# A change to a kernel

A Trainium2 kernel in raw Bass. Each change is traced through the code before it is run; then its result is given, and at the end why.

## The inputs

From the reference program:

~~~python
D_MODEL = 1024
BATCH = 1
SEQ = 512
DEPTH = 2
PLE_DIM = 256
MLA_HEADS = 8
MLA_NOPE = 64
MLA_ROPE = 32
MLA_V = 64
MLA_QK = MLA_NOPE + MLA_ROPE
MLA_Q_LORA = 384
MLA_KV_LORA = 128
ROPE_THETA = 10000.0
Q_BLOCK = 128
FNET_GROUPS = 4
GQA_Q_HEADS = 8
GQA_KV_HEADS = 2
GQA_GROUP = GQA_Q_HEADS // GQA_KV_HEADS
GQA_HEAD_DIM = 64
WINDOW = 128
WIN_BLOCK = 128
FFN_DIM = -(-8 * D_MODEL // (3 * 256)) * 256
RMS_EPS = 1e-6
IN_SPLITS = (MLA_Q_LORA, MLA_KV_LORA, MLA_ROPE,
             GQA_Q_HEADS * GQA_HEAD_DIM, GQA_KV_HEADS * GQA_HEAD_DIM, GQA_KV_HEADS * GQA_HEAD_DIM,
             D_MODEL, D_MODEL, D_MODEL)
IN_COLS = sum(IN_SPLITS)
HEAD_DIM = 64
A_HEADS = 8
B_HEADS = 4
DILATED_CONFIGS = ((128, 1), (512, 4), (2048, 16))
MAX_WINDOW = 2048
A_WIDTH = A_HEADS * HEAD_DIM
B_QK_WIDTH = B_HEADS * 2 * HEAD_DIM
B_V_WIDTH = B_HEADS * 2 * HEAD_DIM
ATTN_IN = 3 * A_WIDTH + 2 * B_QK_WIDTH + B_V_WIDTH
ATTN_OUT = A_WIDTH + B_V_WIDTH
LRU_WIDTH = D_MODEL
def setup_inputs(seed=0):
    out = dict(first_inputs(seed))
    for name, value in second_inputs(seed + 1).items():
        if name != "x":
            out[name + "_2"] = value
    return out
def setup_inputs(seed=0):
    import zlib
    import numpy as np
    out = dict(_drawn_inputs(seed))
    spreads = {}
    factors = {'mla_q_norm': 4.023,
     'gqa_sink': 5.316,
     'attn_norm_2': 6.695,
     'a_q_norm_2': 8.0,
     'a_k_norm_2': 8.0,
     'b_q_norm_2': 8.0,
     'b_k_norm_2': 8.0,
     'b_sub_norm_2': 8.0,
     'b_lam_q1_2': 7.848,
     'b_lam_k1_2': 8.0,
     'rec_norm_2': 8.0,
     'rec_conv_b_2': 5.307,
     'rec_gate_a_b_2': 58.297,
     'rec_gate_x_b_2': 56.971,
     'ffn_norm_2': 5.825,
     'ffn_conv_b_2': 8.0}
    for name, (base, spread) in spreads.items():
        noise = np.random.default_rng([zlib.crc32(name.encode()), seed]).standard_normal(out[name].shape)
        drawn = base * np.exp(spread * noise) if base else spread * noise
        out[name] = __import__('jax').numpy.asarray(drawn.astype(out[name].dtype))
    for name, factor in factors.items():
        out[name] = (out[name] * factor).astype(out[name].dtype)
    return out
~~~

## The kernel

This version passes the check below. Parts that the changes do not touch are left out, as marked.

~~~python
from contextlib import ExitStack
import numpy as np
import concourse.bass as bass
from concourse import mybir
P = 128
SEQ = 512
ST = SEQ // P
DM = 1024
DT = DM // P
LAYERS = 2
FFN1 = 2816
FT1 = FFN1 // P
FFN2 = 3 * DM
FT2 = FFN2 // P
MLA_H, MLA_QK, MLA_NOPE, MLA_ROPE, MLA_V = 8, 96, 64, 32, 64
# ... lines 16 to 32 left out
EPS = 1e-6
# ... lines 34 to 49 left out
AHEAD = 3
# ... lines 51 to 60 left out
    at, n = {}, 0
# ... lines 62 to 71 left out
    for name, tiles in names:
        at[name] = n
# ... lines 74 to 76 left out
def unit_list():
# ... lines 78 to 81 left out
    def gates_and_branch(name, l, rows, gate, tiles=range(DT)):
# ... lines 83 to 85 left out
    for l in range(LAYERS):
# ... lines 87 to 100 left out
        for n in range(FT1):
            product("w_ffn_gate", l, DM, n * P)
            product("w_ffn_up", l, DM, n * P)
# ... lines 104 to 106 left out
        for n in range(DT):
            product("w_ple_gate", l, DM, n * P)
    def conv_ffn(l):
        for n in range(FT2):
            product("ffn_w_up_2", l, DM, n * P)
            product("ffn_w_up_2", l, DM, FFN2 + n * P)
        for n in range(DT):
            product("ffn_w_down_2", l, FFN2, n * P)
    for c in (0, 1, 3, 4, 2, 5):
        for k in range(0, DM, 2 * P):
            u.append(("attn_w_in_2", 0, k, 2 * P, c * SEQ, SEQ))
    for n in range(DT):
        product("attn_w_out_2", 0, DM, n * P)
    conv_ffn(0)
    for half in range(2):
        for n in [*range(DT + 4 * half, DT + 4 * half + 4), half]:
            product("rec_w_in_2", 0, DM, n * P)
        u.append(("rec_gate_a_w_2 rec_gate_x_w_2", 0, half * 4, 0, 0, 0))
    for n in range(2, DT):
        product("rec_w_in_2", 0, DM, n * P)
    for n in range(DT):
        product("rec_w_out_2", 0, DM, n * P)
    conv_ffn(1)
    return u
UNITS = unit_list()
NU = len(UNITS)
FOLD_UNITS = [n for n, unit in enumerate(UNITS) if unit[0] == "w_branch_b mirrored"]
FOLDS = {n: f for f, n in enumerate(FOLD_UNITS)}
HOSTS = ("fourier_branch", "branch_mla")
# ... lines 136 to 142 stand in the diff
        self.src, self.dst, self.gain, self.n, self.stat = src, dst, gain, n, stat
        self.y, self.gy, self.t, self.made, self.kt = y, gy, t, made, kt
        self.first, self.last, self.op, self.mode, self.heads, self.comps = first, last, op, mode, heads, comps
        self.out, self.l, self.proj, self.rope, self.qk, self.att = out, l, proj, rope, qk, att
# ... lines 147 to 153 stand in the diff
        return self.u0 + r * self.units + j
    def bank(self, k):
        if self.kind in HOSTS:
            k %= BANKS - 1
        return (self.t0 + k) % BANKS
    def use(self, k, r=0):
        if self.kind in HOSTS:
            n = BANKS - 1
            return (self.t0 + k % n) // BANKS + k // n
        return (self.t0 + k) // BANKS + r * (self.tiles // BANKS)
# ... lines 164 to 168 left out
def plan():
    steps, count = [], {}
    at = [0, 0]
    def add(kind, reps=1, units=0, tiles=0, per=(), **opt):
        st = Stage(kind, reps, units, tiles, dict(per), u0=at[0], t0=at[1], base=dict(count), **opt)
        at[0] += reps * units
        at[1] += reps * tiles
        for k, v in st.per.items():
# ... lines 177 to 189 stand in the diff
    def operand(src, dst, gain, n, stat, y=None, gy=None, t=0, made=None, ahead=None):
        per = {"operand_hi_ready": n, "operand_ready": n}
        if stat:
            per |= {"square_ready": n, "sum_cleared": 1, "square_added": n}
        if y:
            per |= {"update_ready": n, "residual_updated": n, "residual_kept": n}
        return add("operand", per=per, src=src, dst=dst, gain=gain, n=n, stat=stat, y=y, gy=gy, t=t, made=made,
                   ahead={k: early(v) if v >= AHEAD else v for k, v in (ahead or {}).items()})
    def need(kt):
        return count["operand_ready"] - kt
    def need_hi(kt):
        return count["operand_hi_ready"] - kt
    def branch(kt, src, first, last, op=None, norms=(), reps=4, t=0):
        op, per = need(kt) if op is None else op, {"gate_ready": 2} | ({} if first else {"product_ready": 2})
        if last:
            per |= {"operand_hi_ready": 2, "operand_ready": 2}
        return add("branch", reps, 4, 4, per, kt=kt, src=src, first=first, last=last, op=op, norm=norms, t=t)
    def out_y(src, kt, y, op=None):
        n, op = -(-kt // BLOCKS), need(kt) if op is None else op
        add("zero", per={"sum_cleared": 1})
        return add("out_y", 2, 4 * n, 4, {"square_ready": 4, "square_added": 4}, kt=kt, src=src, y=y, op=op, put_off=True)
    def residual(src, kt, gain):
        n, op = -(-kt // BLOCKS), need(kt)
        per = {}
        if gain:
            add("zero", per={"sum_cleared": 1})
            per = {"operand_hi_ready": 4, "operand_ready": 4, "square_ready": 4, "square_added": 4}
# ... lines 217 to 221 left out
        per = {k: n for k in ("scores_ready", "exp_ready")}
# ... lines 223 to 231 left out
        host.att = add("carried", per=per, mode=mode, heads=groups, out=out, **opt)
    tables = add("tables1", per={"table_stepped": 16, "table_looked_up": 9})
    start = add("init", per={"dft_hi_ready": 1, "dft_lo_ready": 1})
    for l in range(LAYERS):
# ... lines 236 to 241 left out
        pr = add("proj", units=11, tiles=12, per={"keys_copied": 4, "values_turned": 1}, op=op, norm=n, made=start if l == 0 else None)
# ... lines 243 to 245 left out
        cq = add("cq_norms", per={"cq_square_ready": QT + 1, "cq_square_added": QT - 1, "cq_summed": 1, "cq_mean_ready": 2, "cq_factors_ready": 1, "cq_spread": 2, "cq_rows_ready": 2}, proj=pr)
        fb = add("fourier_branch", units=2 * DT, tiles=4 * DT, per={"weights_folded": 2 * DT, "gate_ready": DT, "unfolded": DT, "product_ready": DT}, made=f)
        attention("gqa", GQA_H // 2, "OC", l=l, proj=pr, made=fb)
        fb.tables = tables
        need_oc = need(GQA_H // 2)
# ... lines 251 to 253 left out
        need_cq = need(QT + 1)
        fb.proj = branch(GQA_H // 2, "OC", False, False, need_oc, reps=1)
        fb.proj.begun = True
        rp = add("rope", tiles=1, per={"rope_rotated": 1, "cos_applied": 1, "rope_added": 1, "rope_keys_doubled": 1, "rope_keys_spread": 1}, proj=pr)
        heads = add("mla_heads", units=5, tiles=16, per={"part_multiplied": 4 + 7, "rope_scaled": 1}, op=need_cq, made=cq)
        bm = add("branch_mla", units=2 * (DT - 2), tiles=16, per={"gate_ready": DT - 2, "product_ready": DT - 2}, kt=GQA_H // 2, src="OC", op=need_oc, t=2)
        attention("mla", MLA_H // 2, "OA", l=l, rope=rp, made=bm)
        bm.att.qk, heads.att = heads, bm.att
        branch(MLA_H // 2, "OA", False, True)
        op = need(DT)
        load = add("ple_load", per={"ple_loaded": 16}, l=l, op=op)
        rows = add("ple_in", per={"operand_hi_ready": 2, "operand_ready": 2}, made=load)
        need_rows = need(2)
        out_y("MG", DT, "YH", op).rows = rows
        second = add("ple_first", units=1, tiles=4, per={"ple_projected": 3}, op=need_rows, t=4, put_off=True)
        second.norm = norm("Y", DM, "woven")
        operand("X", "H", f"norm_ffn_pre{l}", DT, True, y="YH", gy=f"norm_mix_post{l}", ahead={3: 3})
        op, op_hi = need(DT), need_hi(DT)
        n = norm("X", DM, "inner", ahead=4)
        if l == LAYERS - 1:
            tables2 = add("tables2_load", per={"tables_loaded": 32})
        add("swiglu", FT1 // 2, 4, 4, {"gate_ready": 2, "product_ready": 2, "operand_hi_ready": 2, "operand_ready": 2}, op=op, norm=n).op_hi = op_hi
        op = need(FT1)
        if l == LAYERS - 1:
            add("tables2", per={"tables_stepped": 7, "table_exps_ready": 2, "decay_abs_ready": 1, "decay_stepped": LP_STEPS + 1}, made=tables2)
        out_y("F1", FT1, "YH", op)
        first = add("ple_first", units=1, tiles=4, per={"ple_projected": 3}, op=need_rows, put_off=True)
        first.norm = norm("Y", DM, "woven")
# ... lines 282 to 290 stand in the diff
    add("qkv", 4, 4, 4, {"rows_multiplied": ST - 1}, op=op, norm=n).op_hi = op_hi
    v = add("qkv", 1, 8, 8, {"rows_multiplied": 2 * (ST - 1), "qk_square_ready": 16, "qk_square_summed": 16, "qk_factors_stepped": 3, "qk_normed": 16}, n=8, op=op)
    qk = add("qk_norm", per={"qk_turned": 16, "placed_by_act": 8, "placed_by_dve": 8}, made=v)
    v.qk = qk
    diff = attention("banded", DIL_H // 2 + DIFF_H, "O2", l=0, qk=qk)
    v.att = diff
    sub = add("sub_norm", att=diff, per={"out_square_ready": 4, "out_squares_summed": 1, "out_mean_ready": 1, "out_factors_ready": 1, "out_factors_spread": 4, "out_scaled": 4, "operand_hi_ready": 4, "operand_ready": 4}, ahead=early(3))
    sub.res = residual("O2", DT, "ffn_norm_20")
    sub.res.halves = True
    def conv_ffn(l, gain):
        op = need(DT)
        n = norm("X", DM, "inner", ahead=3)
        add("zero_u", per={"zeros_set": 1}, taps=3)
        add("conv_ffn", FT2 // 2, 4, 4, {"conv_begun": 4, "conv_tap_added": 8, "gate_ready": 2, "product_ready": 2, "operand_hi_ready": 2, "operand_ready": 2}, l=l, op=op, norm=n)
# ... lines 305 to 307 left out
    op = need(DT)
    n = norm("X", DM, "inner", ahead=3)
    add("zero_u", per={"zeros_set": 1}, taps=4)
    add("recurrent", units=2 + 2 * DT, tiles=4 * DT,
        per={"conv_begun": DT, "conv_tap_added": 3 * DT, "part_multiplied": 14, "gate_ready": DT, "decay_ready": DT, "tanh_ready": DT, "decay_squared": DT, "decay_rest_ready": DT, "root_ready": DT,
             "gated_input_ready": DT, "scan_input_ready": DT, "scan_done": DT, "product_ready": DT, "operand_hi_ready": 2 * DT, "operand_ready": 2 * DT},
        op=op, norm=n)
    residual("RO", DT, "ffn_norm_21").late = True
# ... lines 316 to 320 left out
def build(nc, wall, wnyq, xin, pin, posi, posc, cols, consts, gmask, dft, dftc, dil, lamv, out_):
    with ExitStack() as ctx:
# ... lines 323 to 342 left out
        SG = place("SG", [P, 4, SEQ])
        SQ, TM = place("SQ", [P, 2, SEQ]), place("TM", [P, 2, SEQ])
        ACC = place("ACC", [P, SEQ])
        RBX = place("RBX", [P, SEQ])
        CONST, ONES = place("CONST", [P, P + MLA_QK + 1]), place("ONES", [P, 1])
        IDENT, ROT, INVF = CONST[:, 0:P], CONST[:, P:P + MLA_QK], CONST[:, P + MLA_QK:P + MLA_QK + 1]
        NEGH, VAR = place("NEGH", [P, 16]), place("VAR", [P, 16])
# ... lines 350 to 370 left out
        def work(name, shape, at, dt=F32):
# ... lines 372 to 376 left out
        DFT, PG = work("DFT", [P, 2, 2, 2, HF], 28), work("PG", [P, 2, 2, FGROUPS, FGROUP], 37)
# ... lines 378 to 396 left out
        YP = work("YP", [P, DT, SEQ], 16)
# ... lines 398 to 414 left out
        ps = [ctx.enter_context(nc.psum_tensor(f"ps{b}", [P, SEQ], F32)) for b in range(8)]
        turn_ps, stat_ps = ps[6:8], ps[7]
# ... lines 417 to 422 left out
        bank_free = [sem(f"bank_free{b}") for b in range(BANKS)]
# ... lines 424 to 428 left out
        S = {}
# ... lines 430 to 433 left out
        for st in STEPS:
            for name in st.per:
                sig(name)
        def repeat(e, st, body, peel=0):
# ... lines 438 to 476 left out
        def probs_at(st, q, c=None):
# ... lines 478 to 522 left out
        def ple_at(n):
            return YP[:, n, :] if n < 4 else PLE2[n - 4][:, :]
# ... lines 525 to 559 left out
        def _(pe):
# ... lines 561 to 565 left out
            def three(out_, w_at, x_hi, x_lo, first, last):
                pe.matmul(out_, WHI[w_at], x_hi, start=first, stop=False)
                pe.matmul(out_, WHI[w_at], x_lo, start=False, stop=False)
                return pe.matmul(out_, WLO[w_at], x_hi, start=False, stop=last)
            def tile(st, j, k, r, src, kt, k0=0, ready=None, start=True, stop=True):
# ... lines 571 to 575 left out
                for i in range(kt):
                    if ready is not None:
                        pe.wait_ge(S["operand_ready"], ready + k0 + i + 1)
                    mm = three(ps[st.bank(k)][:, :], (slice(None), s, slice(i * P, i * P + P)), hi[:, k0 + i, :],
                               lo[:, k0 + i, :], start and i == 0, stop and i == kt - 1)
                mm.then_inc(unit_used, 1)
            def norm(st):
                norm_sum(st)
                norm_spread(st)
            def norm_sum(st):
                if st.at("factor_rows_ready", 0) > 0:
                    pe.wait_ge(S["factor_rows_ready"], st.at("factor_rows_ready", 0))
# ... lines 588 to 593 stand in the diff
                    return
                pe.wait_ge(S["factors_ready"], st.at("factors_ready", 1))
                for s in range(ST):
                    mm = pe.transpose(stat_ps[:, s * P:(s + 1) * P], RC[st.rb][:, s:s + 1].to_broadcast([P, P]), IDENT[:, :])
                mm.then_inc(S["factors_spread"], 1)
# ... lines 599 to 601 left out
            def fourier(st):
                for pair_ in range(2):
                    for s in range(ST):
# ... lines 605 to 608 left out
                        at = slice(s * P, (s + 1) * P)
# ... lines 610 to 709 left out
            def proj(st):
# ... lines 711 to 752 left out
            def rope(st):
# ... lines 754 to 758 left out
            def score_operands(st, g, c, t):
                a, b = spans(st.mode, t)
                at, ks, rows = slice(t * P, (t + 1) * P), slice(a * P, b * P), half(c)
# ... lines 762 to 773 left out
            def attention_ready(st):
                pe.wait_ge(S["factor_rows_ready"], st.at("factor_rows_ready", 0))
                if st.mode == "gqa":
                    pe.wait_ge(bank_free[st.proj.bank(11)], st.proj.use(11) + 1)
                    pe.wait_ge(bank_free[st.proj.bank(7)], st.proj.use(7) + 1)
                    pe.wait_ge(S["keys_copied"], st.proj.at("keys_copied", 4))
                if st.mode == "mla":
                    pe.wait_ge(S["rope_keys_spread"], st.rope.at("rope_keys_spread", 1))
# ... lines 782 to 897 left out
            def late_tile(st, j):
                last = st.kt - 1
# ... lines 900 to 906 left out
                part(st, j, j, pair[st.src], last, False, True).then_inc(unit_used, 1)
# ... lines 908 to 1103 left out
            def ple(st):
# ... lines 1105 to 1136 left out
        def _(act):
# ... lines 1138 to 1141 left out
            def split_of(st, j, r=0):
                n = st.unit(j) + AHEAD
                s = n % SLOTS
                if isinstance(r, int) and (n + r * st.units >= NU or n + r * st.units in EARLY):
                    return
                if isinstance(r, int) and n + r * st.units in FOLDS:
                    f = FOLDS[n + r * st.units]
                    act.wait_ge(S["weights_folded"], 2 * f + 2)
                    act.activation(WHI[:, s, :], WF[:, f % FOLDED, :], ACT.Copy).then_inc(wt_hi, 1)
                    return
                act.wait_ge(raw[s], 16 * (n // SLOTS + 1) + r * (16 * (st.units // SLOTS)) if st.units % SLOTS == 0
                            else 16 * (n // SLOTS + 1))
                act.activation(WHI[:, s, :], WRAW[:, s, :], ACT.Copy).then_inc(wt_hi, 1)
            def square(st, src, i, r=0, done="square_ready", slot=None):
                if st.at("square_added", i - 1) > 0:
                    act.wait_ge(S["square_added"], st.at("square_added", i - 1, r))
# ... lines 1158 to 1214 left out
            def norm(st):
                if st.ahead is not None:
                    split_early(st.ahead)
                if st.where != "inner":
                    return
                act.wait_ge(S["factors_spread"], st.at("factors_spread", 1))
                act.activation(RB[st.rb][:, :], stat_ps[:, :], ACT.Copy).then_inc(S["factor_rows_ready"], 1)
# ... lines 1222 to 1271 left out
            def cq_square(st, i):
                act.wait_ge(bank_free[st.proj.bank(i)], st.proj.use(i) + 1)
# ... lines 1274 to 1277 left out
                act.activation(dst, CQ[:, i, :], ACT.Square).then_inc(S["cq_square_ready"], 1)
# ... lines 1279 to 1307 left out
            def branch(st):
                def body(r):
                    for j in range(4):
                        if j % 2 == 0:
                            act.wait_ge(bank_free[st.bank(j)], st.use(j, r) + 1)
                            act.activation(SG[:, j // 2, :], SG[:, j // 2, :], ACT.Sigmoid).then_inc(S["gate_ready"], 1)
                        elif st.last:
                            act.wait_ge(S["product_ready"], st.at("product_ready", 1 + j // 2, r))
# ... lines 1316 to 1319 left out
            def proj(st):
# ... lines 1321 to 1333 left out
            def score_hi(st, n):
                p, h = n // 4, 2 * (n // 4) + n % 2
                k = h if n % 4 < 2 else key_tile(h // 2)
                if n == 0:
                    act.wait_ge(S["rope_keys_spread"], st.rope.at("rope_keys_spread", 1))
                if n == 6:
                    act.wait_ge(bank_free[st.qk.bank(key_tile(3))], st.qk.use(key_tile(3)) + 1)
                act.wait_ge(bank_free[st.qk.bank(k)], st.qk.use(k) + 1)
# ... lines 1342 to 1365 left out
            def rope(st):
# ... lines 1367 to 1382 left out
            def turned_copies(st, q):
# ... lines 1384 to 1389 left out
                for n in range(m, m + (1 if st.mode == "banded" else maps)):
                    act.wait_ge(S["probs_turned"], st.at("probs_turned", n + 1))
                    act.activation(turned_at(st, n)[:, 0:(b - a) * P], turn_ps[n % 2][:, 0:(b - a) * P], ACT.Copy).then_inc(S["turned_copied"], 1)
# ... lines 1393 to 1405 left out
            def out_y(st):
                n = st.units // 4
                def body(r):
                    if st.rows is not None and r == 1:
                        ple_in(st.rows)
                    for j in range(st.units):
                        k = j // n
                        act.wait_ge(unit_used, st.unit(j if j % n == n - 1 else j - 1, r) + 1)
                        if j % n == n - 1:
                            act.wait_ge(S["square_added"], st.at("square_added", k - 1, r))
                            act.activation(SQ[:, k % 2, :], ps[st.bank(k)][:, :], ACT.Square).then_inc(S["square_ready"], 1)
# ... lines 1417 to 1419 left out
            def residual(st):
                n = st.units // 4
                def body(r):
                    for j in range(st.units):
                        k = j // n
                        if j % n == n - 1 and st.gain:
                            act.wait_ge(bank_free[st.bank(k)], st.use(k, r) + 1)
                            act.wait_ge(S["square_added"], st.at("square_added", k - 1, r))
                            t = r * 4 + k
                            act.activation(tile_of(t, HH), tile_of(t, X), ACT.Copy, scale=col(st.gain, t)).then_inc(S["operand_hi_ready"], 1)
                            act.activation(SQ[:, k % 2, :], tile_of(t, X), ACT.Square).then_inc(S["square_ready"], 1)
# ... lines 1431 to 1433 left out
                        if j % n == n - 1 and STEPS[-1].made is st:
# ... lines 1435 to 1437 left out
            def swiglu(st):
                def body(r):
                    first = isinstance(r, int) and r == 0
                    if first:
                        split_of(st, 2, r)
                    for j in range(4):
                        if j % 2 == 0:
                            act.wait_ge(bank_free[st.bank(j)], st.use(j, r) + 1)
                            act.activation(SG[:, j // 2, :], SG[:, j // 2, :], ACT.Silu).then_inc(S["gate_ready"], 1)
                        else:
                            act.wait_ge(S["product_ready"], st.at("product_ready", 1 + j // 2, r))
                            act.activation(tile_of(r * 2 + j // 2, F1H), TM[:, j // 2, :], ACT.Copy).then_inc(S["operand_hi_ready"], 1)
                        if not (first and j == 2):
                            split_of(st, j, r)
# ... lines 1452 to 1459 left out
            def ple_first(st):
                split_of(st, 0)
                for m in range(4):
                    if m == 3:
                        act.wait_ge(unit_used, st.unit(0) + 1)
                    else:
                        act.wait_ge(S["ple_projected"], st.at("ple_projected", m + 1))
                    act.activation(ple_at(st.t + m), ps[st.bank(m)][:, :], ACT.Copy).then_inc(bank_free[st.bank(m)], 1)
            def ple(st):
                def gate(n):
# ... lines 1470 to 1481 stand in the diff
                for n in range(DT):
                    gate(n)
            def tables2_load(st):
                act.dma_start(DIL[:, :, :], dil).then_inc(S["tables_loaded"], 16)
                act.dma_start(LAMV[:, :, :], lamv.broadcast_to([P, 4 * HD]).rearrange("p (a c) -> p a c", a=4)).then_inc(S["tables_loaded"], 16)
# ... lines 1487 to 1491 left out
            def qkv(st):
# ... lines 1493 to 1503 left out
                def squares(*ns):
                    for n in range(*ns):
# ... lines 1506 to 1508 left out
                        act.activation(SQ[:, n % 2, :], QKV[:, n % 4, c0:c0 + SEQ], ACT.Square).then_inc(S["qk_square_ready"], 1)
                def body(r):
                    if isinstance(r, int) and r == 0 and st.norm is not None:
                        split_of(st, 1)
                        split_of(st, 2)
                        act.wait_ge(S["factors_ready"], st.norm.at("factors_ready", 1))
                        copies(0, r)
                        split_of(st, 3)
# ... lines 1517 to 1551 left out
            def sub_norm(st):
                for h in range(DIFF_H):
                    act.wait_ge(S["group_copied"], st.att.at("group_copied", h + 1))
                    act.activation(PT2[:, h, :], UB[:, h, :], ACT.Square).then_inc(S["out_square_ready"], 1)
# ... lines 1556 to 1559 left out
            def conv_tail(st, k, r, w, bias, taps):
                act.wait_ge(bank_free[st.bank(k)], st.use(k, r) + 1)
                act.activation(conv_ps[k][:, :], U[:, k, taps - 1:taps - 1 + SEQ], ACT.Identity, scale=w, bias=bias).then_inc(S["conv_begun"], 1)
            def conv_ffn(st):
                def body(r):
                    for j in range(4):
# ... lines 1566 to 1568 left out
                        if j % 2 == 0:
                            act.wait_ge(S["conv_tap_added"], st.at("conv_tap_added", 2 * j + 2, r))
                            act.activation(SG[:, j, :], conv_ps[j][:, :], ACT.Gelu_apprx_tanh).then_inc(S["gate_ready"], 1)
                        else:
                            act.wait_ge(S["product_ready"], st.at("product_ready", 1 + j // 2, r))
                            act.activation(tile_of(r * 2 + j // 2, F2H), SG[:, j, :], ACT.Copy).then_inc(S["operand_hi_ready"], 1)
                repeat(act, st, body, 1)
            def recurrent(st):
# ... lines 1577 to 1594 left out
                def decay(n):
# ... lines 1596 to 1605 left out
                    act.activation(SQ[:, n % 2, :], DECAY[:, n, :], ACT.Square).then_inc(S["decay_squared"], 1)
# ... lines 1607 to 1614 left out
                def out_hi(n):
                    act.wait_ge(S["product_ready"], st.at("product_ready", n + 1))
# ... lines 1617 to 1666 left out
            does = dict(init=init, operand=operand, norm=norm, fourier=fourier, fourier_branch=fourier_branch, branch=branch, branch_mla=branch_mla, proj=proj, mla_heads=mla_heads,
                        rope=rope, attention=attention, out_y=out_y, residual=residual, swiglu=swiglu, ple_load=ple_load, ple_first=ple_first,
                        ple=ple, tables2_load=tables2_load, tables2=tables2, qkv=qkv, sub_norm=sub_norm, conv_ffn=conv_ffn,
# ... lines 1670 to 1674 left out
        def _(dve):
            def init(st):
                dve.memset(ONES[:, :], 1.0).then_inc(cst, 1)
# ... lines 1678 to 1714 left out
            def operand(st):
# ... lines 1716 to 1719 left out
                for i in range(st.n + 1):
                    if st.y and i < st.n:
                        now = update_ps[i % 3][:, :]
                        if i > 2:
                            dve.wait_ge(S["residual_kept"], st.at("residual_kept", i - 2))
                        dve.scalar_tensor_tensor(now, source[st.y][:, i, :], col(st.gy, i), stat_ps[:, :], ALU.mult, ALU.mult).then_inc(S["update_ready"], 1)
                        dve.wait_ge(S["update_ready"], st.at("update_ready", i + 1))
                        dve.tensor_tensor(now, X[:, i, :], now, ALU.add).then_inc(S["residual_updated"], 1)
# ... lines 1728 to 1739 left out
                if first_of(st):
                    dve.wait_ge(ld, 16)
                    dve.memset(ACC[:, :], 0.0).then_inc(S["sum_cleared"], 1)
                    for i in range(st.n):
# ... lines 1744 to 1749 stand in the diff
                dve.tensor_scalar(VAR[:, 0:ST], stat_ps[:, 0:ST], 1.0 / st.width, EPS, ALU.mult, ALU.add).then_inc(S["mean_square_ready"], 1)
            def zero(st):
                dve.memset(ACC[:, :], 0.0).then_inc(S["sum_cleared"], 1)
            def add_square(st, k, r, slot):
                dve.wait_ge(S["square_added"], st.at("square_added", k, r))
                dve.wait_ge(S["sum_cleared"], st.at("sum_cleared", 1 if first_of(st) else 0))
                dve.tensor_tensor(ACC[:, :], ACC[:, :], SQ[:, slot, :], ALU.add).then_inc(S["square_added"], 1)
            def remainder(st, dst, src, k, r, gain=None):
                hi, lo = dst
                dve.wait_ge(S["operand_hi_ready"], st.at("operand_hi_ready", k, r))
                if gain is None:
# ... lines 1761 to 1775 left out
            def fourier(st):
                for k in range(2 * ST):
# ... lines 1778 to 1782 left out
                    groups = slice(2 * pair_, 2 * pair_ + 2)
                    late, early_ = ps[st.bank(k)][:, :].rearrange("p (g n) -> p g n", g=2), PG[:, 1, s - 2, groups, :]
                    dve.scalar_tensor_tensor(PG[:, 0, s - 2, groups, :], late, RC["X"][:, s:s + 1], early_, ALU.mult, ALU.add)\
                       .then_inc(S["tokens_folded"], 1)
                    dve.scalar_tensor_tensor(early_, late, RC["X"][:, s:s + 1], early_, ALU.mult, ALU.subtract).then_inc(bank_free[st.bank(k)], 1)
# ... lines 1788 to 1799 left out
            def fourier_branch(st):
# ... lines 1801 to 1803 left out
                for q in range(att.heads * ST + DEPTH + 1):
# ... lines 1805 to 1810 left out
                    if 1 <= n <= DT and not odd:
# ... lines 1812 to 1814 left out
                        dve.scalar_tensor_tensor(MG[:, n - 1, :], GT[:, :], 1.0, MG[:, n - 1, :], ALU.add, ALU.mult).then_inc(S["product_ready"], 1)
# ... lines 1816 to 1820 left out
                    if n < DT and not odd:
                        fold_of(st, 2 * n)
                        dve.wait_ge(unit_used, st.unit(2 * n) + 1)
                        if n:
                            dve.wait_ge(S["product_ready"], st.at("product_ready", n))
# ... lines 1826 to 1847 left out
            def branch_mla(st):
                att = st.att
                dve.wait_ge(S["factor_rows_ready"], st.at("factor_rows_ready", 0))
                for q in range(att.heads * ST + DEPTH + 1):
# ... lines 1852 to 1861 left out
                    if part_ == 0 and r:
                        t = r - 1 + st.t
                        dve.wait_ge(bank_free[st.bank(2 * r - 1)], st.use(2 * r - 1) + 1)
                        dve.scalar_tensor_tensor(MG[:, t, :], TM[:, 0, :], 0.5, MG[:, t, :], ALU.mult, ALU.add).then_inc(S["product_ready"], 1)
# ... lines 1866 to 1868 left out
                    if r < DT - 2 and part_ == 2:
                        dve.wait_ge(unit_used, st.unit(2 * r + 1) + 1)
                        dve.wait_ge(S["gate_ready"], st.at("gate_ready", r + 1))
                        if r:
                            dve.wait_ge(S["product_ready"], st.at("product_ready", r))
# ... lines 1874 to 1876 left out
            def scaled(st, k, r, dst, src=None, rb=None, const=None):
                src = ps[st.bank(k)][:, :] if src is None else src
                rb = RBX[:, :] if rb is None else rb
# ... lines 1880 to 1884 left out
            def branch(st):
                dve.wait_ge(S["factor_rows_ready"], st.at("factor_rows_ready", 0))
                def body(r):
                    for j in range(4):
# ... lines 1889 to 1896 left out
                        dve.tensor_tensor(tile_of(t, MG), tile_of(t, MG), TM[:, j // 2, :], ALU.add).then_inc(S["product_ready"], 1)
# ... lines 1898 to 1900 left out
            def proj(st):
# ... lines 1902 to 1954 left out
            def rope(st):
# ... lines 1956 to 2008 left out
            def maps_joined(st, q):
# ... lines 2010 to 2012 left out
                first, second = (probs_at(st, q, c)[:, 0:(b - a) * P] for c in range(2))
                dve.wait_ge(S["probs_weighted"], st.at("probs_weighted", n + 1))
                dve.scalar_tensor_tensor(first, second, RS[:, s:s + 1], first, ALU.mult, ALU.add).then_inc(S["maps_joined"], 1)
            def second_copy(st, q):
# ... lines 2017 to 2021 left out
                dve.tensor_copy(turned_at(st, 2 * q + 1)[:, 0:(b - a) * P], turn_ps[1][:, 0:(b - a) * P]).then_inc(S["second_copied"], 1)
# ... lines 2023 to 2046 left out
            def out_y(st):
                n = st.units // 4
                def body(r):
                    if st.rows is not None and r == 1:
                        ple_in(st.rows)
                    for k in range(4):
                        dve.wait_ge(S["square_ready"], st.at("square_ready", k + 1, r))
                        add_square(st, k, r, k % 2)
                repeat(dve, st, body, 1)
            def residual(st):
                n = st.units // 4
                def body(r):
                    for k in range(4):
# ... lines 2060 to 2062 left out
                        if st.gain:
                            remainder(st, (tile_of(t, HH), tile_of(t, HL)), tile_of(t, X), k + 1, r, col(st.gain, t))
                            dve.wait_ge(S["square_ready"], st.at("square_ready", k + 1, r))
                            add_square(st, k, r, k % 2)
                repeat(dve, st, body)
            def swiglu(st):
                dve.wait_ge(S["factor_rows_ready"], st.at("factor_rows_ready", 0))
                def body(r):
                    for j in range(4):
                        k = j // 2
                        dve.wait_ge(unit_used, st.unit(j, r) + 1)
                        if j % 2 == 0:
                            scaled(st, j, r, SG[:, k, :])
# ... lines 2076 to 2079 left out
                        dve.tensor_tensor(TM[:, k, :], TM[:, k, :], SG[:, k, :], ALU.mult).then_inc(S["product_ready"], 1)
# ... lines 2081 to 2083 left out
                for t in range(2):
                    dve.wait_ge(S["operand_hi_ready"], st.at("operand_hi_ready", t + 1))
                    dve.tensor_tensor(POL[:, t, :], PT_IN[:, t, :], POH[:, t, :].bitcast(F32), ALU.subtract).then_inc(S["operand_ready"], 1)
            def ple(st):
                def add_to_sum(n):
# ... lines 2089 to 2097 stand in the diff
                dve.wait_ge(S["tables_loaded"], st.made.at("tables_loaded", 32))
                for m in range(2):
                    dve.tensor_tensor_reduce(LAMV[:, 2 * m, :], LAMV[:, 2 * m, :], LAMV[:, 2 * m + 1, :], 1.0, 0.0, ALU.mult,
                                             ALU.add, LT[:, m:m + 1]).then_inc(S["tables_stepped"], 1)
                dve.wait_ge(S["table_exps_ready"], st.at("table_exps_ready", 1))
# ... lines 2103 to 2134 left out
            def qkv(st):
# ... lines 2136 to 2142 left out
                dve.tensor_scalar(VQ[:, :], VQ[:, :], 1.0 / HD, EPS, ALU.mult, ALU.add).then_inc(S["qk_factors_stepped"], 1)
# ... lines 2144 to 2158 left out
            def sub_norm(st):
                dve.wait_ge(S["out_squares_summed"], st.at("out_squares_summed", 1))
                dve.tensor_scalar(VAR[:, :], stat_ps[:, 0:DIFF_H * ST], 1.0 / P, EPS, ALU.mult, ALU.add).then_inc(S["out_mean_ready"], 1)
# ... lines 2162 to 2178 left out
            def conv_ffn(st):
                dve.wait_ge(S["factor_rows_ready"], st.at("factor_rows_ready", 0))
                dve.wait_ge(S["zeros_set"], st.at("zeros_set", 0))
                def body(r):
                    for j in range(4):
# ... lines 2184 to 2188 left out
                        if j % 2:
                            dve.wait_ge(S["conv_tap_added"], st.at("conv_tap_added", 2 * j + 2, r))
                            dve.wait_ge(S["gate_ready"], st.at("gate_ready", 1 + j // 2, r))
                            dve.tensor_tensor(SG[:, j, :], conv_ps[j][:, :], SG[:, j - 1, :], ALU.mult).then_inc(S["product_ready"], 1)
                            remainder(st, (tile_of(t, F2H), tile_of(t, F2L)), SG[:, j, :], 1 + j // 2, r)
                repeat(dve, st, body)
            def recurrent(st):
# ... lines 2196 to 2218 left out
                def rest(n):
                    dve.wait_ge(S["tanh_ready"], st.at("tanh_ready", n + 1))
                    dve.wait_ge(S["decay_squared"], st.at("decay_squared", n + 1))
                    dve.scalar_tensor_tensor(RT[:, n, :], SQ[:, n % 2, :], 1.0, RT[:, n, :], ALU.add, ALU.mult).then_inc(S["decay_rest_ready"], 1)
# ... lines 2223 to 2228 left out
                def product(n):
                    dve.wait_ge(S["scan_done"], st.at("scan_done", n + 1))
                    dve.wait_ge(S["gate_ready"], st.at("gate_ready", n + 1))
                    dve.tensor_tensor(gate_at(n), gate_at(n), RT[:, n, :], ALU.mult).then_inc(S["product_ready"], 1)
# ... lines 2233 to 2292 left out
            does = dict(init=init, operand=operand, norm=norm, zero=zero, fourier=fourier, fourier_branch=fourier_branch, branch=branch, branch_mla=branch_mla, proj=proj,
                        mla_heads=mla_heads, rope=rope, attention=attention, out_y=out_y, residual=residual, swiglu=swiglu,
                        ple=ple, tables2=tables2, qkv=qkv, qk_norm=qk_norm, sub_norm=sub_norm, zero_u=zero_u,
# ... lines 2296 to 2300 left out
        def _(pool):
# ... lines 2302 to 2321 left out
            def units(st):
# ... lines 2323 to 2330 left out
                last = st.u0 + st.reps * st.units + AHEAD >= NU
                repeat(pool, st, body, st.reps if last or st.put_off else 1)
            def operand(st):
# ... lines 2334 to 2337 left out
                for i in range(st.n):
                    if st.stat and not first_of(st):
                        pool.wait_ge(S["square_ready"], st.at("square_ready", i + 1))
                        if i:
                            pool.wait_ge(S["square_added"], st.at("square_added", i))
                        pool.tensor_tensor(ACC[:, :], ACC[:, :], SQ[:, i % 2, :], ALU.add).then_inc(S["square_added"], 1)
                    if i in st.ahead and st.ahead[i]:
                        remainder_early(st.ahead[i])
            def norm(st):
                pool.wait_ge(S["mean_square_ready"], st.at("mean_square_ready", 1))
                pool.tensor_tensor(RC[st.rb][:, 0:ST], VAR[:, 0:ST], NEGH[:, 0:ST], ALU.pow).then_inc(S["factors_ready"], 1)
                if st.where in ("now", "woven"):
                    for late in STEPS[max([0] + [k for k in range(STEPS.index(st)) if STEPS[k].where in ("now", "woven")]):STEPS.index(st)]:
                        if late.put_off:
                            remainder_of(late, late.units - 1, late.reps - 1)
                if st.ahead is not None:
                    remainder_early(st.ahead)
# ... lines 2355 to 2390 left out
            def fourier_branch(st):
# ... lines 2392 to 2396 left out
                for q in range(att.heads * ST + 1):
# ... lines 2398 to 2401 left out
                    if q in (3, 4):
# ... lines 2403 to 2405 left out
                        pool.tensor_tensor(ACC[:, :], ACC[:, :], SQ[:, q - 3, :], ALU.add).then_inc(S["cq_square_added"], 1)
# ... lines 2407 to 2409 left out
                pool.tensor_tensor(RC["Q"][:, 0:2 * ST], VAR[:, 0:2 * ST], NEGH[:, 0:2 * ST], ALU.pow).then_inc(S["cq_factors_ready"], 1)
# ... lines 2411 to 2432 left out
            def sub_norm(st):
                pool.wait_ge(S["out_mean_ready"], st.at("out_mean_ready", 1))
                pool.tensor_tensor(RC["Y"][:, :], VAR[:, :], NEGH[:, :], ALU.pow).then_inc(S["out_factors_ready"], 1)
# ... lines 2436 to 2444 left out
    for n, (name, layer, r0, rows, c0, cols) in enumerate(UNITS):
# ... lines 2446 to 2524 left out
~~~

## The check

Each version is built for the chip and then run in the instruction-level simulator with its race detector on. The run must end, and the outputs must be finite and agree with the reference within bounds. A version can fail by a data race, a semaphore race, a deadlock, NaN or inf, wrong values, a read of memory that it has not written, or a refusal by the build. The simulator fills memory that was never written with NaN and refuses most reads of bytes that still belong to an earlier tile.

## Change 1, to the kernel above

~~~diff
--- before.py
+++ after.py
@@ -136,7 +136,7 @@
 class Stage:
     def __init__(self, kind, reps, units, tiles, per, *, u0, t0, base, rb=None, width=0, where=None, src=None, dst=None,
                  gain=None, n=0, stat=False, y=None, gy=None, t=0, made=None, kt=0, first=False, last=False, op=0, mode=None,
-                 heads=0, comps=1, out=None, l=0, proj=None, rope=None, qk=None, att=None, norm=None, taps=0, ahead=None, put_off=False):
+                 heads=0, comps=1, out=None, l=0, proj=None, rope=None, qk=None, att=None, norm=None, taps=0, ahead=None, put_off=False, last_square=None):
         self.kind, self.reps, self.units, self.tiles, self.per = kind, reps, units, tiles, per
         self.u0, self.t0, self.base = u0, t0, base
         self.rb, self.width, self.where = rb, width, where
@@ -147,7 +147,7 @@
         self.norm, self.taps, self.ahead, self.put_off = norm, taps, ahead, put_off
         self.late = False
         self.tables, self.halves, self.begun, self.cq, self.op_hi = None, False, False, None, 0
-        self.rows, self.second = None, None
+        self.rows, self.second, self.last_square = None, None, last_square
     def at(self, signal, k, r=0):
         return self.base.get(signal, 0) + r * self.per.get(signal, 0) + k
     def unit(self, j, r=0):
@@ -177,13 +177,15 @@
             count[k] = count.get(k, 0) + reps * v
         steps.append(st)
         return st
-    def norm(rb, width, where="now", ahead=None):
+    def norm(rb, width, where="now", ahead=None, last=None):
         per = {k: 1 for k in ("norm_summed", "mean_square_ready", "factors_ready")}
         if where != "columns":
             per |= {"factors_spread": 1}
         if where == "inner":
             per |= {"factor_rows_ready": 1}
-        return add("norm", per=per, rb=rb, width=width, where=where, ahead=None if ahead is None else early(ahead))
+        if last is not None:
+            per |= {"others_summed": 1, "others_ready": 1}
+        return add("norm", per=per, rb=rb, width=width, where=where, ahead=None if ahead is None else early(ahead), last_square=last)
     def early(k):
         EARLY.add(at[0] + k)
         return at[0] + k
@@ -282,9 +284,9 @@
         operand("X", "H", None, DT, False, y="YH", gy=f"norm_ffn_post{l}", ahead={3: 3})
         add("zero", per={"sum_cleared": 1})
         op_hi = need_hi(DT)
-        ple = add("ple", units=DT, tiles=DT, per={"product_ready": DT, "square_ready": DT, "square_added": DT}, op=need(DT), made=first, put_off=True)
+        ple = add("ple", units=DT, tiles=DT, per={"product_ready": DT, "square_ready": DT, "square_added": DT - 1, "gate_half_ready": 1, "product_half_ready": 1, "square_half_ready": 1}, op=need(DT), made=first, put_off=True)
         ple.op_hi, ple.second = op_hi, second
-        norm("Y", DM)
+        norm("Y", DM, last=ple)
     operand("X", "H", "attn_norm_20", DT, True, y="YP", gy=f"norm_ple{LAYERS - 1}", ahead={3: 3, 7: 4})
     op, op_hi = need(DT), need_hi(DT)
     n = norm("X", DM, "columns")
@@ -588,6 +590,14 @@
                 pe.wait_ge(S["square_added"], st.at("square_added", 0))
                 for s in range(ST):
                     mm = pe.matmul(stat_ps[:, s:s + 1], ACC[:, s * P:(s + 1) * P], ONES[:, 0:1], start=True, stop=True)
+                if st.last_square is not None:
+                    mm.then_inc(S["others_summed"], 1)
+                    for s in range(ST):
+                        if s == 0:
+                            pe.wait_ge(S["square_half_ready"], st.last_square.at("square_half_ready", 1))
+                        if s == ST // 2:
+                            pe.wait_ge(S["square_ready"], st.last_square.at("square_ready", DT))
+                        mm = pe.matmul(stat_ps[:, ST + s:ST + s + 1], SQ[:, 1, s * P:(s + 1) * P], ONES[:, 0:1], start=True, stop=True)
                 mm.then_inc(S["norm_summed"], 1)
             def norm_spread(st):
                 if st.where == "columns":
@@ -1470,12 +1480,22 @@
                     act.wait_ge(unit_used, st.unit(n) + 1)
                     if n >= 4:
                         act.wait_ge(S["product_ready"], st.at("product_ready", n - 3))
+                    if n == DT - 1:
+                        last_gate(n)
+                        split_of(st, n)
+                        return
                     act.activation(SG[:, n % 4, :], ps[st.bank(n)][:, :], ACT.Sigmoid).then_inc(bank_free[st.bank(n)], 1)
-                    if n == DT - 1:
-                        product_square(n)
                     split_of(st, n)
-                    if n < DT - 1:
-                        product_square(n)
+                    product_square(n)
+                def last_gate(n):
+                    early_, late = slice(0, SEQ // 2), slice(SEQ // 2, SEQ)
+                    act.activation(SG[:, n % 4, early_], ps[st.bank(n)][:, early_], ACT.Sigmoid).then_inc(S["gate_half_ready"], 1)
+                    act.activation(SG[:, n % 4, late], ps[st.bank(n)][:, late], ACT.Sigmoid).then_inc(bank_free[st.bank(n)], 1)
+                    act.wait_ge(S["square_added"], st.at("square_added", n - 1))
+                    act.wait_ge(S["product_half_ready"], st.at("product_half_ready", 1))
+                    act.activation(SQ[:, n % 2, early_], YP[:, n, early_], ACT.Square).then_inc(S["square_half_ready"], 1)
+                    act.wait_ge(S["product_ready"], st.at("product_ready", n + 1))
+                    act.activation(SQ[:, n % 2, late], YP[:, n, late], ACT.Square).then_inc(S["square_ready"], 1)
                 def product_square(n):
                     act.wait_ge(S["product_ready"], st.at("product_ready", n + 1))
                     square(st, YP[:, n, :], n)
@@ -1744,6 +1764,13 @@
                         dve.wait_ge(S["square_ready"], st.at("square_ready", i + 1))
                         add_square(st, i, 0, i % 2)
             def norm(st):
+                if st.last_square is not None:
+                    dve.wait_ge(S["others_summed"], st.at("others_summed", 1))
+                    dve.tensor_scalar(VAR[:, ST:2 * ST], stat_ps[:, 0:ST], 1.0 / st.width, EPS, ALU.mult, ALU.add).then_inc(S["others_ready"], 1)
+                    dve.wait_ge(S["others_ready"], st.at("others_ready", 1))
+                    dve.wait_ge(S["norm_summed"], st.at("norm_summed", 1))
+                    dve.scalar_tensor_tensor(VAR[:, 0:ST], stat_ps[:, ST:2 * ST], 1.0 / st.width, VAR[:, ST:2 * ST], ALU.mult, ALU.add).then_inc(S["mean_square_ready"], 1)
+                    return
                 dve.wait_ge(S["norm_summed"], st.at("norm_summed", 1))
                 if st.at("factor_rows_ready", 0) > 0:
                     dve.wait_ge(S["factor_rows_ready"], st.at("factor_rows_ready", 0))
@@ -2089,9 +2116,18 @@
                     dve.wait_ge(S["square_ready"], st.at("square_ready", n + 1))
                     add_square(st, n, 0, n % 2)
                 for n in range(DT):
-                    dve.wait_ge(bank_free[st.bank(n)], st.use(n) + 1)
+                    if n == DT - 1:
+                        dve.wait_ge(S["gate_half_ready"], st.at("gate_half_ready", 1))
+                    else:
+                        dve.wait_ge(bank_free[st.bank(n)], st.use(n) + 1)
                     rows, m = (st.made, n) if n < 4 else (st.second, n - 4)
                     dve.wait_ge(bank_free[rows.bank(m)], rows.use(m) + 1)
+                    if n == DT - 1:
+                        early_, late = slice(0, SEQ // 2), slice(SEQ // 2, SEQ)
+                        dve.tensor_tensor(YP[:, n, early_], ple_at(n)[:, early_], SG[:, n % 4, early_], ALU.mult).then_inc(S["product_half_ready"], 1)
+                        dve.wait_ge(bank_free[st.bank(n)], st.use(n) + 1)
+                        dve.tensor_tensor(YP[:, n, late], ple_at(n)[:, late], SG[:, n % 4, late], ALU.mult).then_inc(S["product_ready"], 1)
+                        return
                     dve.tensor_tensor(YP[:, n, :], ple_at(n), SG[:, n % 4, :], ALU.mult).then_inc(S["product_ready"], 1)
                     add_to_sum(n)
             def tables2(st):
~~~

### Trace

1. The hunks in order.
 - `Stage` gains `last_square`.
 - `norm(..., last=None)` adds signals `others_summed` and `others_ready`.
 - `ple` now has `square_added` of DT-1 = 7 and three half signals, one each. The norm after it is `norm("Y", DM, last=ple)`.
 - PE `norm_sum`: four more matmuls, from `SQ[:, 1, ...]` into `stat_ps` columns 4..7.
 - ACT `gate`: tile 7 goes to `last_gate`, two halves of 256 columns.
 - DVE `norm`: a new path through `VAR[:, 4:8]`, which returns early.
 - DVE `ple`: tile 7 multiplied in halves, with no last `add_to_sum`.

2. Counts. Does every `ple` signal reach its declared total? `square_ready`: tiles 0..6 through `product_square`, tile 7 through the late half, 8 in all. `square_added`: `add_to_sum` for n = 0..6 gives 7; declared DT-1 = 7. `product_ready`: seven full products and the late half, 8. Each half signal is incremented once. `others_summed` rides the fourth ACC matmul, `norm_summed` the eighth; these are different `mm` objects. Bases of later stages therefore agree, and `for name in st.per: sig(name)` creates the new semaphores.

3. ACT `last_gate`, n = 7, SG slot 3. Is SG[3] still being read? `product_ready` n-3 = 4 is awaited, so product 3 has read it. DVE reads the early half after `gate_half_ready` and the late half after `bank_free`. The PSUM bank is released by the second sigmoid, and ScalarE is strict FIFO by the Trainium skill's tensor engine page, so the first read is ahead of it.

4. SQ slot 1. Its previous use is tile 5. The wait is `st.at("square_added", n - 1)` = base+6, reached when tiles 0..5 are added. The overwrite is closed by that line. The early square waits `product_half_ready`, the late one `product_ready` 8; each reads only its own YP columns. PE reads blocks s = 0,1 (columns 0..255) after `square_half_ready`, and s = 2,3 after `square_ready` at DT. Halves and blocks match.

5. Can the engines wait in a ring? ACT gate(6) gives square 7; DVE add 6 needs it and then proceeds to tile 7, whose early half needs only ACT's first sigmoid. ACT then needs `square_added` base+6, already behind DVE. PE needs `square_added` base+7, then ACT's squares. DVE's `others_summed` precedes PE's half waits. No cycle appears. `split_of(st, 7)` stays after the last square, as before.

6. Arithmetic. VAR[4:8] = others/1024 + EPS; VAR[0:4] = last/1024 + VAR[4:8]. EPS is added once. DVE waits `others_ready` before reading its own result, which the skill's Vector page requires for same-engine read-after-write. Only one input of the `scalar_tensor_tensor` is in PSUM. VAR has 16 columns, so 4:8 fits.

7. Removed wait: the new return skips `factor_rows_ready` on DVE. Could VAR[0:4] still be read by an earlier pow on Pool? DVE's `swiglu` waits `factor_rows_ready`, which follows the inner norm's factors. The later woven Y norm's spread rows are consumed by DVE's operand via `stat_ps`; its opening wait is not printed. PE still has its own `factor_rows_ready` wait, and `others_summed` carries that to DVE. That suspicion finds no failure on printed lines.

8. Reuse of ACC, SQ and YP by the next operand: its update multiplies by `stat_ps` rows, spread after `factors_ready`, which follows `mean_square_ready` and `norm_summed`. PE has by then read ACC and SQ[1].

9. The `stat_ps` bank. `stat_ps` is `ps[7]`, one [128, 512] fp32 tensor, one 2 KiB bank. PE writes columns 0..3 and increments `others_summed`. DVE then issues `dve.tensor_scalar(VAR[:, ST:2 * ST], stat_ps[:, 0:ST], ...)`. Meanwhile PE goes on to `pe.matmul(stat_ps[:, ST + s:ST + s + 1], ...)`. What makes PE hold until DVE's read ends? Its only waits are `square_half_ready` and `square_ready`, both from ACT. ACT's late square depends on DVE's late product, which DVE issues before the `tensor_scalar`, not after it. `others_ready` is awaited by DVE alone. So neither PE's s = 0..3 writes nor DVE's read is ordered before the other.

10. Do they touch the same thing? By bytes, no: columns 0..3 against 4..7. By bank and quadrant, yes: both cover all 128 partitions of bank 7. The skill's PSUM page says a TensorE write and a VectorE read in one bank and quadrant at once collide even at disjoint columns, and that the guard must be by bank. The former code had a single `norm_summed` between PE's writes and DVE's read, so this pair is new. The `start=True` of the new matmuls clears only bits, not data, so columns 0..3 keep their values.

11. Is the overlap reachable? ACC's sums need add 6, while the early square needs the early half product issued after it. The half square may be ready near the end of ACC's four matmuls, and s = 2,3 can follow while DVE starts its read. Schedules with both active exist, and no semaphore forbids them.

12. Weighing. Counts, halves, arithmetic and waits are consistent; no deadlock or wrong value was found. The one fault is the unordered same-bank pair on `ps[7]`, PE write against DVE read. The forecast is a PSUM bank conflict at the first such norm, in layer 0; the remaining doubt is whether disjoint columns are reported.

Verdict before the run: it fails with a data race (chance of passing: 42 in 100).

### Result

The version failed with a data race.

~~~text
PsumBankConflict: PSUM bank conflict (core 0): PE WRITE(ps7) and the earlier DVE READ(ps7) both use PSUM bank 7, partitions 0-31, and nothing orders them: the earlier instruction is DVE instruction #589 and engine PE is only synchronized with DVE instructions through #587.
Prior Instruction I-16171 : DVE TensorScalarPtr wait:S[others_summed]>=1 out=[dt.float32@VAR_66_set+4:[[16, 128], [1, 4]]] in=[dt.float32@ps7_set:[[512, 128], [1, 4]], 0.0009765625, 0.000001] op0=AluOpType.mult reverse0=False op1=AluOpType.add reverse1=False apply_transpose=False is_tensor_scalar_addr=False is_scalar_tensor_tensor=False is_tensor_tensor_scan=False negate_second_output=False  update:S[others_ready]++1
Current Instruction I-4027 :  PE Matmult wait:S[square_half_ready]>=1 out=[dt.float32@ps7_set+4:[[512, 128], [1, 1]]] in=[dt.float32@ONES_64_set:[[1, 128], [1, 1]], dt.float32@SQ_59_set+512:[[1024, 128], [1, 128]]] start_tensor_calc=True stop_tensor_calc=True tile_size=(128, 128) tile_position=(0, 0) 
~~~

## Trying a fix

Step 9 found it. DVE #589, the `tensor_scalar` reading ps7 columns 0..3, is unordered with PE's matmul into ps7+4; PE is synchronized only through DVE #587. PE must wait for `others_ready`, which that read increments, before its first write to columns 4..7.

~~~diff
--- before.py
+++ after.py
@@ -593,4 +593,5 @@
                 if st.last_square is not None:
                     mm.then_inc(S["others_summed"], 1)
+                    pe.wait_ge(S["others_ready"], st.at("others_ready", 1))
                     for s in range(ST):
                         if s == 0:
~~~

`others_ready` is raised when the read of bank 7 completes, so all four new matmuls follow it; `norm_summed` already orders DVE's second read. DVE needs only `others_summed`, raised before PE's new wait, so no ring forms. The next layer's `others_ready` increment follows that layer's `others_summed`, hence this wait. Totals and columns do not change. The remaining risk is a fault hidden behind this one, such as the skipped `factor_rows_ready` wait, though PE's own wait appears to carry that order. Chance of passing: 88 in 100.

The patched version passed the check.

The run confirms that waiting for `others_ready` removes the conflict and that no second fault shows in the simulator; the patched version was not run on a chip. The patch cures the fault. It gives up the overlap of PE's four new matmuls with DVE's first read, though the early half square can still be made meanwhile. Putting the second sums in another bank could keep that overlap, but whether one is free there rests partly on left-out lines.

## Why change 1 failed

The deciding rule, on the Trainium skill's PSUM page, is that two engines' accesses are kept apart by bank and 32-partition quadrant, not by address. Before the change one increment of `norm_summed` followed PE's last sum, and DVE read only after it.

A chip would be exposed as well: the PSUM page reports `PSUM_COLLISION` and mostly wrong read data when the two accesses coincide, disjoint columns included. Whether they coincide in this kernel on a chip is not run.

The trace in hindsight. The forecast was right. Steps 9 and 10 decided it: one asked what holds PE until DVE's read ends, the other supplied the bank rule. Step 7 could not check operand's opening wait, which is not printed; the patched version keeps the early return and passed, so the check finds no fault there. Step 11 argued reachability by likely timing; the message needs only the missing order. The doubt in step 12, whether disjoint columns are reported, is settled: they are.

To carry over. When one reduction into a PSUM bank is split so that another engine reads the first part while TensorE goes on writing the second, check that a wait orders those writes after that read, or that the parts lie in different banks or in different 32-partition quadrants; separate columns are not enough. The same holds for any two of TensorE, ScalarE and VectorE, reads and writes alike.
